# A change to a kernel

A Trainium2 kernel in Tile. Each change is traced through the code before it is run; then its result is given, and at the end why.

## The inputs

From the reference program:

~~~python
D_MODEL = 2048
BATCH = 1
SEQ = 256
DEPTH = 1
HEAD_DIM = 128
N_HEADS_DIFF = 6
N_HEADS_MOBA = 4
N_HEADS_DIL = 6
N_SELF_HEADS = N_HEADS_DIFF + N_HEADS_MOBA + N_HEADS_DIL
W_DIFF = N_HEADS_DIFF * HEAD_DIM
W_MOBA = N_HEADS_MOBA * HEAD_DIM
W_DIL = N_HEADS_DIL * HEAD_DIM
MIX_WIDTH = W_DIFF + W_MOBA + W_DIL
DIFF_QK_DIM = HEAD_DIM // 2
Q_BLOCK = 128
MOBA_BLOCK = 256
MOBA_TOPK = 3
MOBA_Q_CHUNK = 64
DIL_PAIRS = ((128, 1), (512, 4), (2048, 16))
DIL_BLOCK = 128
N_BUCKETS = 32
REL_MAX_DIST = 2048
N_MEM = 256
N_MEM_HEADS = 4
MEM_WIDTH = N_MEM_HEADS * HEAD_DIM
D_FF = 5632
CONV_WIDTH = 3
NORM_EPS = 1e-6
NEG_INF = -1e30
kernel_name = 'hybrid_diff_moba_dilated_trunk'
_drawn_inputs = setup_inputs
def setup_inputs(seed: int = 0) -> dict:
    key = jax.random.key(seed)
    ks = jax.random.split(key, 19)
    f32 = jnp.float32
    def w(k, shape, fan_in):
        return jax.random.normal(k, shape, f32) * fan_in ** -0.5
    def gain(k, shape):
        return 1.0 + 0.02 * jax.random.normal(k, shape, f32)
    return {
        'x': jax.random.normal(ks[0], (BATCH, SEQ, D_MODEL), f32),
        'mem': jax.random.normal(ks[1], (BATCH, N_MEM, D_MODEL), f32),
        'w_in': w(ks[2], (DEPTH, D_MODEL, 3 * MIX_WIDTH), D_MODEL),
        'w_out': w(ks[3], (DEPTH, MIX_WIDTH, D_MODEL), MIX_WIDTH),
        'g_mix': gain(ks[4], (DEPTH, D_MODEL)),
        'diff_lambda': 0.1 * jax.random.normal(ks[5], (DEPTH, 4, DIFF_QK_DIM), f32),
        'diff_subln': gain(ks[6], (DEPTH, HEAD_DIM)),
        'rel_bias_table': 0.3 * jax.random.normal(ks[7], (N_BUCKETS, N_SELF_HEADS), f32),
        'g_cross': gain(ks[8], (DEPTH, D_MODEL)),
        'g_mem': gain(ks[9], (DEPTH, D_MODEL)),
        'w_cq': w(ks[10], (DEPTH, D_MODEL, MEM_WIDTH), D_MODEL),
        'w_ckv': w(ks[11], (DEPTH, D_MODEL, 2 * MEM_WIDTH), D_MODEL),
        'w_co': w(ks[12], (DEPTH, MEM_WIDTH, D_MODEL), MEM_WIDTH),
        'g_ffn': gain(ks[13], (DEPTH, D_MODEL)),
        'w_up': w(ks[14], (DEPTH, D_MODEL, 2 * D_FF), D_MODEL),
        'conv_w': w(ks[15], (DEPTH, CONV_WIDTH, D_FF), CONV_WIDTH),
        'conv_b': 0.01 * jax.random.normal(ks[16], (DEPTH, D_FF), f32),
        'w_down': w(ks[17], (DEPTH, D_FF, D_MODEL), D_FF),
        'g_final': gain(ks[18], (D_MODEL,)),
    }
def setup_inputs(seed=0):
    import zlib
    import numpy as np
    out = dict(_drawn_inputs(seed))
    spreads = {}
    factors = {'g_mix': 3.32,
     'diff_subln': 5.417,
     'g_cross': 8.0,
     'g_mem': 8.0,
     'g_ffn': 4.043,
     'conv_b': 28.277,
     'g_final': 8.083}
    for name, (base, spread) in spreads.items():
        noise = np.random.default_rng([zlib.crc32(name.encode()), seed]).standard_normal(out[name].shape)
        drawn = base * np.exp(spread * noise) if base else spread * noise
        out[name] = __import__('jax').numpy.asarray(drawn.astype(out[name].dtype))
    for name, factor in factors.items():
        out[name] = (out[name] * factor).astype(out[name].dtype)
    return out
~~~

## The kernel

This version passes the check below.

~~~python
import math
from contextlib import ExitStack
import numpy as np
import concourse.bass as bass
import concourse.tile as tile
from concourse import mybir
from concourse.masks import make_identity
from concourse._compat import with_exitstack
F32 = mybir.dt.float32
F32R = mybir.dt.float32r
AF = mybir.ActivationFunctionType
ALU = mybir.AluOpType
AX = mybir.AxisListType
P = 128
D = 2048
S = 256
NT = 2
KD = D // P
HA, HB, HC = 6, 4, 6
NH = HA + HB + HC
DFF = 5632
KF = DFF // P
CW = 3
NMH = 4
MW = NMH * P
NBUCK = 32
EPS = 1e-6
NEG = -1.0e30
LAM_INIT = 0.8 - 0.6 * math.exp(-0.3 * 0)
HALF = 1024
NRAW = 4
NSPLIT = 5
LEAD = 4
NACC = 5
MIX, MEM, CROSS, FFN = range(4)
GCOLS = 128
BUCKET_AT = list(range(17)) + [22, 30, 40, 54, 73, 99, 134, 182, 246]
RL = 384
def bias_constants():
    dist = 255 - np.arange(RL)
    bucket = np.searchsorted(np.array(BUCKET_AT), np.maximum(dist, 0), side="right") - 1
    onehot = np.zeros((NBUCK, RL), np.float32)
    onehot[bucket, np.arange(RL)] = dist >= 0
    add = np.full((NH, RL), NEG, np.float32)
    add[: HA + HB, dist >= 0] = 0.0
    times = (dist <= 128).astype(int) + (dist % 4 == 0) + (dist % 16 == 0)
    seen = (dist >= 0) & (times > 0)
    add[HA + HB :, seen] = np.log(times[seen].astype(np.float64)).astype(np.float32)
    return onehot, add
@with_exitstack
def trunk(ctx, tc, x, mem, w_in, w_out, diff_lambda, rel_bias_table, w_cq, w_ckv, w_co, w_up, conv, w_down,
          g_final, onehot, biasadd, out):
    nc = tc.nc
    PE, DVE, ACT, POOL, SP = nc.tensor, nc.vector, nc.scalar, nc.gpsimd, nc.sync
    PSUM = bass.MemoryType.PSUM
    cst = ctx.enter_context(tc.tile_pool(name="cst", bufs=1))
    wpool = ctx.enter_context(tc.tile_pool(name="wpool", bufs=1))
    tmp = ctx.enter_context(tc.tile_pool(name="tmp", bufs=1))
    buf0 = ctx.enter_context(tc.tile_pool(name="buf0", bufs=1))
    psum = ctx.enter_context(tc.tile_pool(name="psum", bufs=1, space=PSUM))
    dram = ctx.enter_context(tc.tile_pool(name="dram", bufs=1, space=bass.MemoryType.DRAM))
    att_ctx = ExitStack()
    buf1 = att_ctx.enter_context(tc.tile_pool(name="buf1", bufs=1))
    head_ctx = ExitStack()
    pools = {"att": head_ctx.enter_context(tc.tile_pool(name="heads", bufs=1))}
    ctx.enter_context(tc.manual_schedule())
    def acc_tile():
        return psum.tile([P, 512], F32, tag="acc", name="acc", bufs=NACC)
    def at_tile():
        return psum.tile([P, 512], F32, tag="at", name="at", bufs=8 - NACC)
    turn = [0]
    def any_tile():
        turn[0] += 1
        return (acc_tile if turn[0] % 8 < NACC else at_tile)()
    def small(n, name, bufs=4):
        return tmp.tile([P, n], F32, tag=f"sm_{name}", name=name, bufs=bufs)
    class Piece:
        def __init__(self, srcs, mm, extra=None):
            self.srcs, self.mm, self.extra = srcs, mm, extra
            self.raw = None
            self.parts = [None, None]
    pieces = []
    def wsrc(w, row0, nk, col0, ncol):
        pitch = w.shape[-1]
        return bass.AP(tensor=w.tensor, offset=w.offset + row0 * pitch + col0,
                       ap=[[pitch, P], [P * pitch, nk], [1, ncol]])
    def new_raw(p):
        if p.raw is None:
            p.raw = wpool.tile([P, 2 * HALF], F32, tag="raw", name="raw", bufs=NRAW)
    def load(p):
        new_raw(p)
        at = 0
        for src in p.srcs:
            n = 1
            for _, c in src.ap[1:]:
                n *= c
            dst = p.raw[:, at:at + n]
            if len(src.ap) == 3:
                dst = dst.rearrange("p (k n) -> p k n", k=src.ap[1][1])
            SP.dma_start(dst, src)
            at += n
        assert at == 2 * HALF
    def load_half(p, h):
        new_raw(p)
        src = p.srcs[0]
        k = src.ap[1][1] // 2
        half = bass.AP(tensor=src.tensor, offset=src.offset + h * k * src.ap[1][0],
                       ap=[list(src.ap[0]), [src.ap[1][0], k], list(src.ap[2])])
        SP.dma_start(p.raw[:, h * HALF:(h + 1) * HALF].rearrange("p (k n) -> p k n", k=k), half)
    def split_hi(p, h):
        hi = wpool.tile([P, HALF], F32R, tag="hi", name="hi", bufs=NSPLIT)
        lo = wpool.tile([P, HALF], F32R, tag="lo", name="lo", bufs=NSPLIT)
        ACT.copy(hi, p.raw[:, h * HALF:(h + 1) * HALF])
        p.parts[h] = (hi, lo)
        if p.extra is not None and h == 0:
            p.extra[0]()
    def split_lo(p, h):
        hi, lo = p.parts[h]
        DVE.tensor_tensor(lo, p.raw[:, h * HALF:(h + 1) * HALF], hi.bitcast(F32), op=ALU.subtract)
        if p.extra is not None and h == 0:
            p.extra[1]()
    pre, post = {}, {}
    def before(i, f):
        pre.setdefault(i, []).append(f)
    def after(i, f):
        post.setdefault(i, []).append(f)
    def now():
        return 2 * len(pieces)
    cur = [0]
    xin = cst.tile([P, GCOLS + KD * S], F32, name="xin")
    gT = xin[:, :4 * KD + 1]
    subg = gT[:, 4 * KD:]
    xT = xin[:, GCOLS:].rearrange("p (k n) -> p k n", k=KD)
    mhalf = cst.tile([P, 1], F32, name="mhalf")
    POOL.memset(mhalf, -0.5)
    ones = cst.tile([P, 1], F32, name="ones")
    POOL.memset(ones, 1.0)
    ident = cst.tile([P, P], F32, name="ident")
    make_identity(nc, ident)
    def rstd_of(ss, n, width, r=None):
        ms = small(width, f"ms{width}")
        DVE.tensor_scalar(ms, ss, 1.0 / n, EPS, op0=ALU.mult, op1=ALU.add)
        if r is None:
            r = small(width, f"rstd{width}")
        POOL.tensor_tensor(r, ms, mhalf.to_broadcast([P, width]) if width > 1 else mhalf, op=ALU.pow)
        return r
    def high(src, g, dst, k):
        ACT.activation(dst()[:, k, :S], src, AF.Copy, scale=gT[:, g * KD + k:g * KD + k + 1])
    def low(src, g, dst, k):
        DVE.scalar_tensor_tensor(dst()[:, k, S:], src, gT[:, g * KD + k:g * KD + k + 1], dst()[:, k, :S].bitcast(F32),
                                 op0=ALU.mult, op1=ALU.subtract)
    def put(i, src, g, dst, k):
        for j in range(2):
            after(i, lambda j=j: high(src(k + j), g, dst, k + j))
            before(i + 1, lambda j=j: low(src(k + j), g, dst, k + j))
    def xblock(k):
        return xT[:, k, :]
    rcol, rrow = {}, {}
    squares = {}
    def square_part(i, key, c, src):
        st = {}
        def square():
            tag, bufs = ("v", 2) if key == "x" else ("sq", 1) if c else ("sqsum", 2)
            st["t"] = t = pools["att"].tile([P, NT, 512], F32, tag=tag, name="sq", bufs=bufs).rearrange("p t n -> p (t n)")
            if not c:
                squares[key] = t
            ACT.activation(t, src(), AF.Square)
        after(i, square)
        if c:
            before(i + 1, lambda: DVE.tensor_tensor(squares[key], squares[key], st["t"], op=ALU.add))
    def norm_factors(i, key):
        st = {}
        def fold():
            q = squares[key]
            for n in (2 * S, S):
                DVE.tensor_tensor(q[:, :n], q[:, :n], q[:, n:2 * n], op=ALU.add)
        def total():
            st["s"] = at_tile()
            for t in range(NT):
                PE.matmul(st["s"][:, t:t + 1], squares[key][:, t * P:(t + 1) * P], ones, start=True, stop=True)
        def column():
            rcol[key] = tmp.tile([P, 2], F32, name=f"rcol_{key}")
            rstd_of(st["s"][:, :2], D, 2, rcol[key])
        def turn():
            st["p"] = at_tile()
            for t in range(NT):
                PE.matmul(st["p"][:, t * P:(t + 1) * P], rcol[key][:, t:t + 1].to_broadcast([P, P]), ident,
                          start=True, stop=True)
        def row():
            rrow[key] = tmp.tile([P, S], F32, tag="rrow", name="rrow", bufs=2)
            ACT.copy(rrow[key], st["p"][:, :S])
        before(i, fold)
        after(i, total)
        before(i + 1, column)
        after(i + 2, turn)
        after(i + 3, row)
    def square_sum(src, acc, n=512):
        junk = tmp.tile([P, 512], mybir.dt.bfloat16, tag="junk", name="junk", bufs=1)
        ACT.activation(junk[:, :n], src, AF.Square, accum_out=acc)
    def sources(w, ks, col0, ncol):
        srcs, at = [], 0
        while at < len(ks):
            n = 1
            while at + n < len(ks) and ks[at + n] == ks[at] + n:
                n += 1
            srcs.append(wsrc(w, ks[at] * P, n, col0, ncol))
            at += n
        return srcs
    def wstat_chunk(w, col0, src, evac, korder=tuple(range(KD)), bank=acc_tile, wide=True):
        accs = [None] * 4
        last = len(korder) // 4 - 1
        def mm(pi):
            def f(p, h):
                hi, lo = (a.rearrange("p (k n) -> p k n", k=2) for a in p.parts[h])
                if pi == 0 and h == 0:
                    accs[:] = [bank() for _ in range(4)]
                def high(n, j):
                    i = 4 * pi + 2 * h + j
                    w, x = hi[:, j, n * P:(n + 1) * P], src()[:, korder[i], :]
                    if wide:
                        PE.matmul(accs[n], w, x, start=(i == 0), stop=False)
                    else:
                        PE.matmul(accs[n][:, :S], w, x[:, :S], start=(i == 0), stop=False)
                        PE.matmul(accs[n][:, :S], w, x[:, S:], start=False, stop=False)
                def low(n, j):
                    i = 4 * pi + 2 * h + j
                    PE.matmul(accs[n][:, :S], lo[:, j, n * P:(n + 1) * P], src()[:, korder[i], :S], start=False,
                              stop=(i == len(korder) - 1))
                if cur[0] <= 2:
                    for f in (high, low):
                        for j in range(2):
                            for n in range(4):
                                f(n, j)
                    return
                for n in range(4):
                    for j in range(2):
                        high(n, j)
                        low(n, j)
                    if pi == last and h == 1:
                        evac(n, accs[n])
            return f
        for pi in range(last + 1):
            pieces.append(Piece(sources(w, korder[4 * pi:4 * pi + 4], col0, 512), mm(pi)))
    def astat_chunk(w, col0, ncol, src, evac, korder):
        accs = [None] * NT
        nk = 2 * HALF // ncol
        nkh = nk // 2
        last = len(korder) // nk - 1
        def mm(pi):
            def f(p, h):
                hi, lo = (a.rearrange("p (k n) -> p k n", k=nkh) for a in p.parts[h])
                for t in range(NT):
                    if pi == 0 and h == 0:
                        accs[t] = acc_tile()
                    o = accs[t][:, :ncol]
                    for j in range(nkh):
                        i = nk * pi + nkh * h + j
                        k = korder[i]
                        xh = src()[:, k, t * P:(t + 1) * P]
                        xl = src()[:, k, S + t * P:S + (t + 1) * P]
                        PE.matmul(o, xh, hi[:, j, :], start=(i == 0), stop=False)
                        PE.matmul(o, xh, lo[:, j, :], start=False, stop=False)
                        PE.matmul(o, xl, hi[:, j, :], start=False, stop=(i == len(korder) - 1))
                    if pi == last and h == 1:
                        evac(t, o)
            return f
        for pi in range(last + 1):
            pieces.append(Piece(sources(w, korder[pi * nk:(pi + 1) * nk], col0, ncol), mm(pi)))
    def merge(a):
        t = tmp.tile([P, S], F32, tag="mg", name="mg", bufs=4)
        ACT.copy(t, a[:, S:])
        DVE.tensor_tensor(t, a[:, :S], t, op=ALU.add)
        return t
    def turned(a):
        return a.rearrange("p (t n) -> p t n", t=2)[:, :, ::-1]
    def merge_to(n, place, a, scale, key, wait=0, order=lambda a: a):
        m = merge(a)
        before(cur[0] + 1 + wait + n // 2,
               lambda: DVE.scalar_tensor_tensor(place(), order(m), scale, order(rrow[key]), op0=ALU.mult,
                                                op1=ALU.mult))
    def high_low(hi, lo, x, scale=1.0):
        ACT.activation(hi, x, AF.Copy, scale=scale)
        DVE.scalar_tensor_tensor(lo, x, scale, hi.bitcast(F32), op0=ALU.mult, op1=ALU.subtract)
    qT, kT, vN = {}, {}, {}
    hT = {}
    mixed = {}
    cross = {}
    lam = small(1, "lam", 1)
    bias_dram = dram.tile([NH, RL], F32, name="bias_dram")
    BT = {}
    def load_bias(h):
        BT[h] = pools["att"].tile([P, S], F32, tag="bias", name="bias", bufs=4)
        src = bass.AP(tensor=bias_dram.tensor, offset=bias_dram.offset + h * RL, ap=[[1, P], [1, S]])
        SP.dma_start(BT[h], src)
    def store_high(h, dst, o, scale=1.0):
        ACT.activation(dst[:, h, :S], o, AF.Copy, scale=scale)
    def store_low(h, dst, o, scale=1.0):
        DVE.scalar_tensor_tensor(dst[:, h, S:], o, scale, dst[:, h, :S].bitcast(F32), op0=ALU.mult,
                                 op1=ALU.subtract)
    SEG = (slice(0, P), slice(P, 3 * P))
    def products(out, a, b, first=True, last=True):
        for i, (u, w) in enumerate(((0, 0), (0, 1), (1, 0))):
            PE.matmul(out, a[u], b[w], start=first and i == 0, stop=last and i == 2)
    def spare(n):
        return mixed["t"][:, HA + 2 * (n % 2):HA + 2 * (n % 2) + 2, :]
    def parts_high(n, h):
        for j, x in enumerate((qT[h], kT[h])):
            o = P * (1 - j)
            ACT.copy(spare(n)[:, j, o:S], x[:, o:])
    def parts_low(n, h):
        for j, x in enumerate((qT[h], kT[h])):
            o = P * (1 - j)
            DVE.tensor_tensor(spare(n)[:, j, S + o:], x[:, o:], spare(n)[:, j, o:S].bitcast(F32),
                              op=ALU.subtract)
    def scores(n, h, lo=0, hi=P):
        sp = at_tile()
        PE.matmul(sp[:, SEG[0]], qT[h][lo:hi, :P], kT[h][lo:hi, :P], start=True, stop=True)
        w = spare(n)[lo:hi]
        products(sp[:, SEG[1]], [w[:, 0, u * S + P:(u + 1) * S] for u in range(2)],
                 [w[:, 1, u * S:(u + 1) * S] for u in range(2)])
        return sp
    def biased(sp, b, nm):
        s = pools["att"].tile([P, RL], F32, tag="s", name="s", bufs=3)
        m = small(2, "m")
        for t, bt in enumerate((b[:, P:], b)):
            DVE.tensor_tensor_reduce(out=s[:, SEG[t]], in0=sp[:, SEG[t]], in1=bt, scale=1.0, scalar=-3.0e38,
                                     op0=ALU.add, op1=ALU.max, accum_out=m[:, t:t + 1])
        DVE.tensor_scalar_mul(nm, m, -1.0)
        return s
    def exps(s, nm, l):
        for t in range(2):
            ACT.activation(s[:, SEG[t]], s[:, SEG[t]], AF.Exp, bias=nm[:, t:t + 1], accum_out=l[:, t:t + 1])
    def transposed(s):
        pt = at_tile()
        for j in range(3):
            PE.transpose(pt[:, j * P:(j + 1) * P], s[:, j * P:(j + 1) * P], ident)
        return pt
    def copied(pt):
        t = pools["att"].tile([P, RL], F32, tag="pt", name="pt", bufs=4)
        ACT.copy(t.rearrange("p (j n) -> p j n", j=3), pt[:, :3 * P].rearrange("p (j n) -> p j n", j=3)[:, :, ::-1])
        return t
    def set_in(st, key, f):
        st[key] = f()
    def plain_head(i, n, h, v, vcol, ipv=0):
        st = {}
        def softmax():
            st["nm"], st["l"] = small(2, "nm"), small(2, "l2")
            st["s"] = biased(st["sp"], BT[h], st["nm"])
        def normal():
            r = small(2, "r2")
            DVE.reciprocal(r, st["l"])
            for t in range(2):
                DVE.tensor_scalar_mul(st["s"][:, SEG[t]], st["s"][:, SEG[t]], r[:, t:t + 1])
        def pv():
            pt, vv = st["pt"], vN[v]
            st["o"] = o = at_tile()
            c = slice(vcol * P, (vcol + 1) * P)
            PE.matmul(o[:, :S], vv[:, 0, c], pt[:, :S], start=True, stop=False)
            PE.matmul(o[:, P:S], vv[:, 1, c], pt[:, S:3 * P], start=False, stop=True)
        after(i - 1, lambda: parts_high(n, h))
        before(i, lambda: parts_low(n, h))
        after(i, lambda: set_in(st, "sp", lambda: scores(n, h)))
        before(i + 1, softmax)
        after(i + 1, lambda: exps(st["s"], st["nm"], st["l"]))
        before(i + 2, normal)
        after(i + 3, lambda: set_in(st, "tp", lambda: transposed(st["s"])))
        after(i + 4, lambda: set_in(st, "pt", lambda: copied(st["tp"])))
        j = max(i + 5, ipv)
        after(j, pv)
        after(j + 1, lambda: store_high(h, mixed["t"], st["o"][:, :S]))
        before(j + 2, lambda: store_low(h, mixed["t"], st["o"][:, :S]))
    def diff_head(i, n, h, v, vcol):
        st = {}
        def score():
            st["sp"] = [scores(n, h, 64 * c, 64 * c + 64) for c in range(2)]
        def softmax():
            st["nm"], st["l"] = small(4, "nm4"), small(4, "l4")
            st["s"] = [biased(st["sp"][c], BT[h], st["nm"][:, 2 * c:2 * c + 2]) for c in range(2)]
        def exp():
            for c in range(2):
                exps(st["s"][c], st["nm"][:, 2 * c:2 * c + 2], st["l"][:, 2 * c:2 * c + 2])
        def normal():
            r, rl = small(4, "r4"), small(2, "rl")
            DVE.reciprocal(r, st["l"])
            DVE.tensor_scalar_mul(rl, r[:, 2:], lam)
            s0, s1 = st["s"]
            for t in range(2):
                DVE.tensor_scalar_mul(s1[:, SEG[t]], s1[:, SEG[t]], rl[:, t:t + 1])
            for t in range(2):
                DVE.scalar_tensor_tensor(s0[:, SEG[t]], s0[:, SEG[t]], r[:, t:t + 1], s1[:, SEG[t]],
                                         op0=ALU.mult, op1=ALU.subtract)
        def pv():
            pt, vv = st["pt"], vN[v]
            st["o"] = o = at_tile()
            c = slice(vcol * P, (vcol + 1) * P)
            PE.matmul(o[:, :P], pt[:, :P], vv[:, 0, c], start=True, stop=True)
            PE.matmul(o[:, P:S], pt[:, P:S], vv[:, 0, c], start=True, stop=False)
            PE.matmul(o[:, P:S], pt[:, S:3 * P], vv[:, 1, c], start=False, stop=True)
        def square():
            st["ss"] = small(2, "ss2")
            for t in range(2):
                square_sum(st["o"][:, t * P:(t + 1) * P], st["ss"][:, t:t + 1], P)
        def factor():
            st["r"] = rstd_of(st["ss"], P, 2)
        def subnorm():
            st["on"] = pools["att"].tile([P, S], F32, tag="on", name="on", bufs=2)
            for t in range(2):
                DVE.tensor_scalar_mul(st["on"][:, t * P:(t + 1) * P], st["o"][:, t * P:(t + 1) * P],
                                      st["r"][:, t:t + 1])
        def turn():
            st["ot"] = at_tile()
            for t in range(2):
                PE.transpose(st["ot"][:, t * P:(t + 1) * P], st["on"][:, t * P:(t + 1) * P], ident)
        after(i - 1, lambda: parts_high(n, h))
        before(i, lambda: parts_low(n, h))
        after(i, score)
        before(i + 1, softmax)
        after(i + 1, exp)
        before(i + 2, normal)
        after(i + 3, lambda: set_in(st, "tp", lambda: transposed(st["s"][0])))
        after(i + 4, lambda: set_in(st, "pt", lambda: copied(st["tp"])))
        after(i + 5, pv)
        after(i + 6, square)
        before(i + 7, factor)
        before(i + 8, subnorm)
        after(i + 9, turn)
        after(i + 10, lambda: store_high(h, mixed["t"], st["ot"][:, :S], subg))
        before(i + 11, lambda: store_low(h, mixed["t"], st["ot"][:, :S], subg))
    def cross_head(i, h, ipv):
        st = {}
        def score():
            st["sp"] = sp = (acc_tile if h % 2 else at_tile)()
            q, k = qT["x", h], kT["x", h]
            for t in range(2):
                products(sp[:, t * S:(t + 1) * S], [q[:, u, t * P:(t + 1) * P] for u in range(2)],
                         [k[:, u, :] for u in range(2)])
        def maxima():
            m, st["nm"] = small(2, "m"), small(2, "nm")
            DVE.tensor_reduce(m, st["sp"].rearrange("p (t n) -> p t n", t=2), axis=AX.X, op=ALU.max)
            DVE.tensor_scalar_mul(st["nm"], m, -1.0)
        def exp():
            st["s"] = pools["att"].tile([P, 512], F32, tag="s", name="s", bufs=3)
            st["l"] = small(2, "l2")
            for t in range(2):
                sl = slice(t * S, (t + 1) * S)
                ACT.activation(st["s"][:, sl], st["sp"][:, sl], AF.Exp, bias=st["nm"][:, t:t + 1],
                               accum_out=st["l"][:, t:t + 1])
        def normal():
            r = small(2, "r2")
            DVE.reciprocal(r, st["l"])
            for t in range(2):
                sl = slice(t * S, (t + 1) * S)
                DVE.tensor_scalar_mul(st["s"][:, sl], st["s"][:, sl], r[:, t:t + 1])
        def turn():
            st["tp"] = (acc_tile if h % 2 else at_tile)()
            for t in range(2):
                for kb in range(2):
                    PE.transpose(st["tp"][:, (2 * kb + t) * P:(2 * kb + t + 1) * P],
                                 st["s"][:, (2 * t + kb) * P:(2 * t + kb + 1) * P], ident)
        pt = [lambda u=u: cross["t"][:, NMH + 2 * h + u, :] for u in range(2)]
        def low():
            DVE.tensor_tensor(pt[1](), st["tp"], pt[0]().bitcast(F32), op=ALU.subtract)
        def pv():
            vv = [cross["t"][:, 3 * NMH + 2 * u:3 * NMH + 2 * u + 2, h * P:(h + 1) * P] for u in range(2)]
            st["o"] = o = at_tile()
            for kb in range(2):
                products(o[:, :S], [x[:, kb, :] for x in vv], [x()[:, kb * S:(kb + 1) * S] for x in pt],
                         kb == 0, kb == 1)
            high_low(cross["t"][:, h, :S], cross["t"][:, h, S:], o[:, :S])
        after(i, score)
        before(i + 1, maxima)
        after(i + 1, exp)
        before(i + 2, normal)
        after(i + 2, turn)
        after(i + 3, lambda: ACT.copy(pt[0](), st["tp"]))
        before(i + 4, low)
        after(ipv, pv)
    def group(col0, nheads, h0, tag, qscale):
        def put(dst, h, scale):
            def f(n, a):
                dst[h] = t = pools["att"].tile([P, S], F32, tag="qk", name="qk", bufs=16)
                late = 6 if cur[0] < KD // 2 else 0
                if dst is qT:
                    merge_to(n, lambda: t.rearrange("p (t n) -> p t n", t=2), a, scale, "x", late, turned)
                else:
                    merge_to(n, lambda: t, a, scale, "x", late)
            return f
        puts = [put(qT, h0 + i, qscale) for i in range(nheads)] + [put(kT, h0 + i, 1.0) for i in range(nheads)]
        for c in range(2 * nheads // 4):
            wstat_chunk(w_in, col0 + c * 512, lambda: hT["h"], lambda n, a, c=c: puts[4 * c + n](n, a))
        vcol = col0 + 2 * nheads * P
        done = 0
        while done < nheads * P:
            ncol = min(512, nheads * P - done)
            key = (tag, done // 512)
            def evac(t, o, key=key, ncol=ncol):
                if t == 0:
                    vN[key] = pools["att"].tile([P, NT, 512], F32, tag="v", name="v", bufs=2)
                ACT.activation(vN[key][:, t, :ncol], o, AF.Copy, scale=rcol["x"][:, t:t + 1])
            astat_chunk(w_in, vcol + done, ncol, lambda: hT["h"], evac, list(range(KD)))
            done += ncol
    A0, B0, C0 = 0, 3 * HA * P, 3 * (HA + HB) * P
    group(A0, HA, 0, "A", 64 ** -0.5)
    startA = now()
    group(C0, HC, HA + HB, "C", P ** -0.5)
    startC = now()
    group(B0, HB, HA, "B", P ** -0.5)
    startB = now() - 8
    order = []
    for h in range(HA):
        i = startA + (0, 6, 11, 17, 22, 28)[h]
        order.append((i, h))
        diff_head(i, h, h, ("A", h // 4), h % 4)
    for j in range(HC):
        order.append((startC + 3 * j, HA + HB + j))
        plain_head(startC + 3 * j, HA + j, HA + HB + j, ("C", j // 4), j % 4)
    for j in range(HB):
        i = startB + (1, 3, 4, 6)[j]
        order.append((i, HA + j))
        plain_head(i, HA + HC + j, HA + j, ("B", 0), j, startB + 8)
    for i, h in order:
        after(i - 6, lambda h=h: load_bias(h))
    def add_out(c, wide=True):
        def evac(n, a):
            xk = xT[:, 4 * c + n, :]
            if wide:
                DVE.tensor_tensor(xk, a[:, S:], xk, op=ALU.add)
            DVE.tensor_tensor(xk, a[:, :S], xk, op=ALU.add)
        return evac
    def xpart(c):
        return xT[:, 4 * c:4 * c + 4, :].rearrange("p k n -> p (k n)")
    korder = list(range(HA)) + list(range(HA + HB, NH)) + list(range(HA, HA + HB))
    wstat_chunk(w_out, 0, lambda: mixed["t"], add_out(0), korder)
    memdone = now()
    for c in range(1, 4):
        wstat_chunk(w_out, c * 512, lambda: mixed["t"], add_out(c), korder)
    memx = {}
    def load_mem(i):
        memx[i] = pools["att"].tile([P, 4, S], F32, tag="mem", name="memx", bufs=1)
        SP.dma_start(memx[i], mem[:, 4 * i:4 * i + 4, :])
    def new_mem():
        hT["mem"] = buf0.tile([P, KD, 2 * S], F32R, tag="hT", name="hT")
    def open_cross():
        head_ctx.close()
        pools.update(att=att_ctx.enter_context(tc.tile_pool(name="cross", bufs=1)))
    after(memdone - 1, open_cross)
    after(memdone - 1, lambda: load_mem(0))
    before(memdone, new_mem)
    for i in range(4):
        at = memdone + 2 + 6 * i
        for c in range(2):
            put(at + c, lambda k, i=i: memx[i][:, k - 4 * i, :], MEM, lambda: hT["mem"], 4 * i + 2 * c)
        square_part(at + 1, "mem", i, lambda i=i: memx[i].rearrange("p k n -> p (k n)"))
        if i:
            after(at - 3, lambda i=i: load_mem(i))
    startX = now()
    norm_factors(memdone + 23, "mem")
    for c in range(4):
        square_part(memdone + 8 * c, "x1", c, lambda c=c: xpart(c))
    norm_factors(startX + 2, "x1")
    wstat_chunk(w_ckv, 0, lambda: hT["mem"], lambda n, a: put_qk(kT, n, a, 1.0, "mem"))
    def put_qk(dst, n, a, scale, key):
        m = merge(a)
        i = cur[0] + 1 + n // 2
        dst["x", n] = w = pools["att"].tile([P, 2, S], F32R, tag="qk", name="qk", bufs=2 * NMH)
        before(i, lambda: DVE.scalar_tensor_tensor(m, m, scale, rrow[key], op0=ALU.mult, op1=ALU.mult))
        after(i, lambda: ACT.copy(w[:, 0, :], m))
        before(i + 1, lambda: DVE.tensor_tensor(w[:, 1, :], m, w[:, 0, :].bitcast(F32), op=ALU.subtract))
    def new_h1():
        hT["h1"] = buf1.tile([P, KD, 2 * S], F32R, tag="hT", name="hT")
    before(startX, new_h1)
    for i in range(8):
        put(startX + i, xblock, CROSS, lambda: hT["h1"], 2 * i)
    wstat_chunk(w_cq, 0, lambda: hT["h1"], lambda n, a: put_qk(qT, n, a, P ** -0.5, "x1"))
    startV = now()
    def new_cross():
        cross["t"] = buf1.tile([P, KD, 2 * S], F32R, tag="hT", name="hT")
    def evac_v(u):
        def f(t, o):
            hi, lo = (cross["t"][:, 3 * NMH + 2 * w + t, u * S:(u + 1) * S] for w in range(2))
            high_low(hi, lo, o, rcol["mem"][:, t:t + 1])
        return f
    before(startV + 1, new_cross)
    for u in range(2):
        astat_chunk(w_ckv, MW + u * S, S, lambda: hT["mem"], evac_v(u), list(range(KD)))
    for h in range(NMH):
        cross_head(startV + (1, 1, 2, 2)[h], h, startV + (5, 6, 7, 7)[h])
    startO = now()
    for c in range(4):
        wstat_chunk(w_co, c * 512, lambda: cross["t"], add_out(c, False), list(range(NMH)), wide=False)
    startF = now()
    ffn = {}
    def new_h2():
        hT["h2"] = buf0.tile([P, KD, 2 * S], F32R, tag="hT", name="hT")
    before(startO + 1, new_h2)
    for c in range(8):
        put(startO + 2 + c, xblock, FFN, lambda: hT["h2"], 2 * c)
    for c in range(4):
        square_part(startO + 2 * c + 3, "x2", c, lambda c=c: xpart(c))
    def open_ffn():
        att_ctx.close()
        f = ctx.enter_context(tc.tile_pool(name="ffn", bufs=1))
        ffn["p"] = f
        ffn["a"] = f.tile([P, KF, S], F32, name="a")
    after(startF + 6, open_ffn)
    norm_factors(startF + 3, "x2")
    gate = {}
    def evac_g(c, n, a):
        m = merge(a)
        k = 4 * c + n
        def conv():
            DVE.tensor_tensor(m, m, rrow["x2"], op=ALU.mult)
            gate[k] = y = ffn["p"].tile([P, S], F32, tag="y", name="y", bufs=6)
            DVE.tensor_scalar(y, m, convT[:, k, CW - 1:CW], convT[:, k, CW:CW + 1], op0=ALU.mult, op1=ALU.add)
            for j in range(1, CW):
                DVE.scalar_tensor_tensor(y[:, j:], m[:, :S - j], convT[:, k, CW - 1 - j:CW - j], y[:, j:],
                                         op0=ALU.mult, op1=ALU.add)
        before(cur[0] + 1 + n, conv)
        after(cur[0] + 1 + n, lambda: ACT.activation(gate[k], gate[k], AF.Silu))
    def evac_u(c, n, a):
        m = merge(a)
        k = 4 * c + n
        def gated():
            DVE.tensor_tensor(m, m, rrow["x2"], op=ALU.mult)
            DVE.tensor_tensor(ffn["a"][:, k, :], m, gate.pop(k), op=ALU.mult)
        before(cur[0] + 1 + n, gated)
    for c in range(DFF // 512):
        wstat_chunk(w_up, c * 512, lambda: hT["h2"], lambda n, a, c=c: evac_g(c, n, a),
                    bank=any_tile)
        wstat_chunk(w_up, DFF + c * 512, lambda: hT["h2"], lambda n, a, c=c: evac_u(c, n, a),
                    bank=any_tile)
    def turn_back(i, c):
        st = []
        def turn():
            for t in range(NT):
                st.append(any_tile())
                for j in range(4):
                    PE.transpose(st[t][:, j * P:(j + 1) * P], xT[:, 4 * c + j, t * P:(t + 1) * P], ident)
        def back():
            for t in range(NT):
                ACT.copy(xtok(t, c), st[t])
        after(i, turn)
        after(i + 1, back)
    def xtok(t, c):
        return xT[:, 4 * c + 2 * t:4 * c + 2 * t + 2, :].rearrange("p k n -> p (k n)")
    for c in range(4):
        turn_back(startF + 20 + 8 * c, c)
    outs = {}
    parts = {}
    TAIL = 2
    def a_high(k):
        f = ffn["p"]
        hi = f.tile([P, S], F32R, tag="ah", name="ah", bufs=4)
        lo = f.tile([P, S], F32R, tag="al", name="al", bufs=4)
        ACT.copy(hi, ffn["a"][:, k, :])
        parts[k] = hi, lo
    def a_low(k):
        hi, lo = parts[k]
        DVE.tensor_tensor(lo, ffn["a"][:, k, :], hi.bitcast(F32), op=ALU.subtract)
    def down_mm(p, k, h, t, n):
        hi, lo = p.parts[h]
        ah, al = (a[:, t * P:(t + 1) * P] for a in parts[k])
        o = outs[t, 2 * h + n]
        wh, wl = hi[:, n * 512:(n + 1) * 512], lo[:, n * 512:(n + 1) * 512]
        PE.matmul(o, ah, wh, start=(k == 0), stop=False)
        PE.matmul(o, ah, wl, start=False, stop=False)
        PE.matmul(o, al, wh, start=False, stop=(k == KF - 1))
    ss3 = small(8, "ss3", 1)
    fin = {}
    def finish(n, t, og, r):
        col = slice(n * 512, (n + 1) * 512)
        if t and n % 2:
            DVE.scalar_tensor_tensor(og[:, col], xtok(t, n), r, gfin["t"][:, col], op0=ALU.mult, op1=ALU.mult)
        elif t or n < 2:
            ACT.activation(og[:, col], og[:, col], AF.Copy, scale=r)
        else:
            (DVE, POOL)[n - 2].tensor_scalar_mul(og[:, col], og[:, col], r)
        SP.dma_start(out[t * P:(t + 1) * P, col], og[:, col])
    def down(k):
        def f(p, h):
            if k == 0 and h == 0:
                for t in range(NT):
                    for n in range(4):
                        outs[t, n] = any_tile()
            fin[k] = p
            if k < KF - TAIL:
                for t in range(NT):
                    for n in range(2):
                        down_mm(p, k, h, t, n)
            elif k == KF - 1 and h == 1:
                done = None
                for t in range(NT):
                    og = wpool.tile([P, 2 * HALF], F32, tag="raw", name="raw", bufs=NRAW)
                    ms = small(2, "msf")
                    ss = ss3[:, 4 * t:4 * t + 4]
                    for n in range(4):
                        for kk in range(KF - TAIL, KF):
                            down_mm(fin[kk], kk, n // 2, t, n % 2)
                        col = slice(n * 512, (n + 1) * 512)
                        xc = xtok(t, n)
                        DVE.tensor_tensor(xc, outs[t, n], xc, op=ALU.add)
                        square_sum(xc, ss[:, n:n + 1])
                        if done:
                            for m in ((3, 0, 1), (2,), (), ())[n]:
                                finish(m, *done)
                        gains = ((), (0,), (), (2,)) if t else ((0,), (1,), (2,), (3,))
                        for m in gains[n]:
                            col = slice(m * 512, (m + 1) * 512)
                            DVE.tensor_tensor(og[:, col], xtok(t, m), gfin["t"][:, col], op=ALU.mult)
                    DVE.reduce_sum(ms[:, 0:1], ss[:, :3], axis=AX.X)
                    DVE.tensor_scalar(ms[:, 0:1], ms[:, 0:1], 1.0 / D, EPS, op0=ALU.mult, op1=ALU.add)
                    DVE.scalar_tensor_tensor(ms[:, 1:2], ss[:, 3:4], 1.0 / D, ms[:, 0:1], op0=ALU.mult, op1=ALU.add)
                    r = small(1, "rfin")
                    POOL.tensor_tensor(r, ms[:, 1:2], mhalf, op=ALU.pow)
                    done = t, og, r
                for n in range(4):
                    finish(n, *done)
        return f
    for k in range(KF):
        src = bass.AP(tensor=w_down.tensor, offset=w_down.offset + k * P * D, ap=[[D, P], [1, D]])
        pieces.append(Piece([src], down(k), (lambda k=k: a_high(k), lambda k=k: a_low(k))))
    gfin = {}
    def load_final():
        gfin["t"] = ffn["p"].tile([P, D], F32, name="gfin")
        SP.dma_start(gfin["t"], bass.AP(tensor=g_final.tensor, offset=g_final.offset, ap=[[0, P], [1, D]]))
    after(startF + 10, load_final)
    def load_x(a, n):
        c = slice(GCOLS + a * S if a else 0, GCOLS + (a + n) * S)
        SP.dma_start(xin[:, c], x[:, c])
    def load_block(eng, p, k):
        new_raw(p)
        src = p.srcs[0]
        eng.dma_start(p.raw[:, k * 512:(k + 1) * 512],
                      bass.AP(tensor=src.tensor, offset=src.offset + k * src.ap[1][0],
                              ap=[list(src.ap[0]), list(src.ap[2])]))
    load_x(0, 2)
    load_block(ACT, pieces[0], 0)
    load_block(SP, pieces[0], 1)
    ACT.copy(small(1, "first", 1), mhalf)
    load_x(2, 2)
    load_half(pieces[0], 1)
    load_x(4, 2)
    load_half(pieces[1], 0)
    load_x(6, 2)
    load_half(pieces[1], 1)
    load_x(8, 4)
    load_half(pieces[2], 0)
    load_half(pieces[2], 1)
    load_x(12, 4)
    hold = wpool.tile([P, 2 * HALF], F32, tag="raw", name="raw", bufs=NRAW)
    POOL.memset(hold[:, :1], 0.0)
    before(8, lambda: DVE.tensor_copy(small(1, "held", 1), hold[:, :1]))
    warm = acc_tile()
    for _ in range(24):
        PE.transpose(warm[:, :P], ident, ident)
    hT["h"] = buf0.tile([P, KD, 2 * S], F32R, tag="hT", name="hT")
    def put_x(k):
        for f in (high, low):
            for j in range(2):
                f(xblock(k + j), MIX, lambda: hT["h"], k + j)
    def split(i):
        split_hi(pieces[i // 2], i % 2)
        split_lo(pieces[i // 2], i % 2)
    put_x(0)
    p = pieces[0]
    p.parts[0] = hi, lo = [wpool.tile([P, HALF], F32R, tag=t, name=t, bufs=NSPLIT) for t in ("hi", "lo")]
    for j in range(2):
        c = slice(j * 512, (j + 1) * 512)
        ACT.copy(hi[:, c], p.raw[:, c])
        DVE.tensor_tensor(lo[:, c], p.raw[:, c], hi[:, c].bitcast(F32), op=ALU.subtract)
    put_x(2)
    split(1)
    load(pieces[3])
    nload = 4
    for i in range(6):
        after(i, lambda i=i: (put_x(2 * i + 4), split(i + 2)))
    for c in range(4):
        square_part(c + 5, "x", c, lambda c=c: xpart(c))
    norm_factors(10, "x")
    mixed["t"] = buf1.tile([P, KD, 2 * S], F32R, tag="hT", name="hT")
    table = cst.tile([NBUCK, NH], F32, name="table")
    convT = cst.tile([P, KF, CW + 1], F32, name="convT")
    oh = pools["att"].tile([P, RL], F32, tag="s", name="s", bufs=3)[:NBUCK]
    badd = pools["att"].tile([P, RL], F32, tag="s", name="s", bufs=3)[:NH]
    lp = pools["att"].tile([P, S], F32, tag="on", name="on", bufs=2).rearrange("p (a b) -> p a b", a=4)
    def load_small():
        SP.dma_start(table, rel_bias_table)
        SP.dma_start(oh, onehot)
        SP.dma_start(badd, biasadd)
        SP.dma_start(lp, bass.AP(tensor=diff_lambda.tensor, offset=diff_lambda.offset, ap=[[0, P], [64, 4], [1, 64]]))
        SP.dma_start(convT, conv)
    after(6, load_small)
    def setup_small():
        DVE.tensor_scalar_mul(subg, subg, 1.0 - LAM_INIT)
        e = small(2, "lamsum", 1)
        for i in range(2):
            j = tmp.tile([P, 64], F32, tag="lj", name="lj", bufs=1)
            DVE.tensor_tensor_reduce(out=j, in0=lp[:, 2 * i, :], in1=lp[:, 2 * i + 1, :], scale=1.0, scalar=0.0,
                                     op0=ALU.mult, op1=ALU.add, accum_out=e[:, i:i + 1])
        ACT.activation(e, e, AF.Exp)
        DVE.tensor_tensor(lam, e[:, 0:1], e[:, 1:2], op=ALU.subtract)
        DVE.tensor_scalar_add(lam, lam, LAM_INIT)
        pr = at_tile()
        PE.matmul(pr[:NH, :RL], table, oh, start=True, stop=True)
        rev = pools["att"].tile([P, RL], F32, tag="s", name="s", bufs=3)[:NH]
        DVE.tensor_tensor(rev, pr[:NH, :RL], badd, op=ALU.add)
        POOL.dma_start(bias_dram, rev)
    after(15, setup_small)
    nsplit = 8
    for i in range(2 * len(pieces)):
        cur[0] = i
        new = []
        while nsplit < min(2 * len(pieces), i + 1 + LEAD if i > 2 else 0):
            while nload < len(pieces) and nload <= nsplit // 2 + NRAW - 2:
                load(pieces[nload])
                nload += 1
            new.append((pieces[nsplit // 2], nsplit % 2))
            nsplit += 1
        for p, h in new:
            split_hi(p, h)
        for f in pre.pop(i, []):
            f()
        for p, h in new:
            split_lo(p, h)
        pieces[i // 2].mm(pieces[i // 2], i % 2)
        for f in post.pop(i, []):
            f()
    assert not pre and not post, (sorted(pre), sorted(post))
def packed(a):
    return a.reshape(-1, P, a.shape[-1]).transpose(1, 0, 2)
def kernel(**inputs):
    import concourse.bacc as bacc
    from concourse.bass_utils import run_bass_kernel_spmd
    v = {name: np.asarray(a) for name, a in inputs.items()}
    gains = [packed(v[n][0][:, None])[:, :, 0] for n in ("g_mix", "g_mem", "g_cross", "g_ffn")]
    x = np.zeros((P, GCOLS + KD * S), np.float32)
    x[:, :4 * KD + 1] = np.concatenate(gains + [v["diff_subln"][0][:, None]], axis=1)
    x[:, GCOLS:] = packed(v["x"][0].T).reshape(P, -1)
    conv = packed(np.concatenate([v["conv_w"][0], v["conv_b"]], axis=0).T)
    onehot, add = bias_constants()
    arrays = {"x": x, "mem": packed(v["mem"][0].T), "w_in": v["w_in"][0],
              "w_out": v["w_out"][0], "diff_lambda": v["diff_lambda"][0], "rel_bias_table": v["rel_bias_table"],
              "w_cq": v["w_cq"][0], "w_ckv": v["w_ckv"][0], "w_co": v["w_co"][0], "w_up": v["w_up"][0],
              "conv": conv, "w_down": v["w_down"][0], "g_final": v["g_final"], "onehot": onehot, "biasadd": add}
    arrays = {f"in_{name}": np.ascontiguousarray(a) for name, a in arrays.items()}
    nc = bacc.Bacc("TRN2", target_bir_lowering=False, num_devices=1)
    args = [nc.dram_tensor(name, a.shape, mybir.dt.from_np(a.dtype), kind="ExternalInput").ap()
            for name, a in arrays.items()]
    args.append(nc.dram_tensor("out_0", (S, D), F32, kind="ExternalOutput").ap())
    with tile.TileContext(nc) as tc:
        trunk(tc, *args)
    r = run_bass_kernel_spmd(nc, [arrays], core_ids=[0])
    return np.asarray(r.results[0]["out_0"]).reshape(1, S, D)
~~~

## The check

Each version is built for the chip and then run in the instruction-level simulator with its race detector on. The run must end, and the outputs must be finite and agree with the reference within bounds. A version can fail by a data race, a semaphore race, a deadlock, NaN or inf, wrong values, a read of memory that it has not written, or a refusal by the build. The simulator fills memory that was never written with NaN and refuses most reads of bytes that still belong to an earlier tile. Tile gives a tile its slot at its first write; tiles of one tag take their slots in the order in which the code first writes them, while other ready work may be reordered; a deadlock over slots is found when the kernel is built.

## Change 1, to the kernel above

~~~diff
--- before.py
+++ after.py
@@ -312,13 +312,23 @@
             o = P * (1 - j)
             DVE.tensor_tensor(spare(n)[:, j, S + o:], x[:, o:], spare(n)[:, j, o:S].bitcast(F32),
                               op=ALU.subtract)
-    def scores(n, h, lo=0, hi=P):
-        sp = at_tile()
-        PE.matmul(sp[:, SEG[0]], qT[h][lo:hi, :P], kT[h][lo:hi, :P], start=True, stop=True)
-        w = spare(n)[lo:hi]
-        products(sp[:, SEG[1]], [w[:, 0, u * S + P:(u + 1) * S] for u in range(2)],
-                 [w[:, 1, u * S:(u + 1) * S] for u in range(2)])
-        return sp
+    def scores(n, h, rows):
+        sps = [at_tile() for _ in rows]
+        for sp, r in zip(sps, rows):
+            PE.matmul(sp[:, SEG[0]], qT[h][r, :P], kT[h][r, :P], start=True, stop=True)
+        def rest():
+            for i, (u, v) in enumerate(((0, 0), (0, 1), (1, 0))):
+                for sp, r in zip(sps, rows):
+                    w = spare(n)[r]
+                    PE.matmul(sp[:, SEG[1]], w[:, 0, u * S + P:(u + 1) * S], w[:, 1, v * S:(v + 1) * S],
+                              start=(i == 0), stop=(i == 2))
+        last.append(rest)
+        return sps
+    last = []
+    def rest_of_scores():
+        for f in last:
+            f()
+        last.clear()
     def biased(sp, b, nm):
         s = pools["att"].tile([P, RL], F32, tag="s", name="s", bufs=3)
         m = small(2, "m")
@@ -341,7 +351,7 @@
         return t
     def set_in(st, key, f):
         st[key] = f()
-    def plain_head(i, n, h, v, vcol, ipv=0):
+    def plain_head(i, itr, ipv, n, h, v, vcol):
         st = {}
         def softmax():
             st["nm"], st["l"] = small(2, "nm"), small(2, "l2")
@@ -359,20 +369,20 @@
             PE.matmul(o[:, P:S], vv[:, 1, c], pt[:, S:3 * P], start=False, stop=True)
         after(i - 1, lambda: parts_high(n, h))
         before(i, lambda: parts_low(n, h))
-        after(i, lambda: set_in(st, "sp", lambda: scores(n, h)))
+        after(i, lambda: set_in(st, "sp", lambda: scores(n, h, [slice(0, P)])[0]))
         before(i + 1, softmax)
         after(i + 1, lambda: exps(st["s"], st["nm"], st["l"]))
         before(i + 2, normal)
-        after(i + 3, lambda: set_in(st, "tp", lambda: transposed(st["s"])))
-        after(i + 4, lambda: set_in(st, "pt", lambda: copied(st["tp"])))
-        j = max(i + 5, ipv)
+        after(itr, lambda: set_in(st, "tp", lambda: transposed(st["s"])))
+        after(itr + 1, lambda: set_in(st, "pt", lambda: copied(st["tp"])))
+        j = ipv
         after(j, pv)
         after(j + 1, lambda: store_high(h, mixed["t"], st["o"][:, :S]))
         before(j + 2, lambda: store_low(h, mixed["t"], st["o"][:, :S]))
     def diff_head(i, n, h, v, vcol):
         st = {}
         def score():
-            st["sp"] = [scores(n, h, 64 * c, 64 * c + 64) for c in range(2)]
+            st["sp"] = scores(n, h, [slice(0, 64), slice(64, P)])
         def softmax():
             st["nm"], st["l"] = small(4, "nm4"), small(4, "l4")
             st["s"] = [biased(st["sp"][c], BT[h], st["nm"][:, 2 * c:2 * c + 2]) for c in range(2)]
@@ -419,10 +429,10 @@
         before(i + 2, normal)
         after(i + 3, lambda: set_in(st, "tp", lambda: transposed(st["s"][0])))
         after(i + 4, lambda: set_in(st, "pt", lambda: copied(st["tp"])))
-        after(i + 5, pv)
-        after(i + 6, square)
-        before(i + 7, factor)
-        before(i + 8, subnorm)
+        after(i + 6, pv)
+        after(i + 7, square)
+        before(i + 8, factor)
+        before(i + 9, subnorm)
         after(i + 9, turn)
         after(i + 10, lambda: store_high(h, mixed["t"], st["ot"][:, :S], subg))
         before(i + 11, lambda: store_low(h, mixed["t"], st["ot"][:, :S], subg))
@@ -508,16 +518,19 @@
     startB = now() - 8
     order = []
     for h in range(HA):
-        i = startA + (0, 6, 11, 17, 22, 28)[h]
+        i = startA - 2 + 6 * h
         order.append((i, h))
         diff_head(i, h, h, ("A", h // 4), h % 4)
     for j in range(HC):
-        order.append((startC + 3 * j, HA + HB + j))
-        plain_head(startC + 3 * j, HA + j, HA + HB + j, ("C", j // 4), j % 4)
-    for j in range(HB):
-        i = startB + (1, 3, 4, 6)[j]
+        i = startC - 2 + 3 * j
+        order.append((i, HA + HB + j))
+        plain_head(i, i + 3, i + 6, HA + j, HA + HB + j, ("C", j // 4), j % 4)
+    for j, at in enumerate(((3, 5, 8), (3, 5, 9), (6, 8, 12), (6, 9, 12))):
+        i, itr, ipv = (startB + a for a in at)
         order.append((i, HA + j))
-        plain_head(i, HA + HC + j, HA + j, ("B", 0), j, startB + 8)
+        plain_head(i, itr, ipv, HA + HC + j, HA + j, ("B", 0), j)
+    for i in range(startA - 2, startB + 9):
+        after(i, rest_of_scores)
     for i, h in order:
         after(i - 6, lambda h=h: load_bias(h))
     def add_out(c, wide=True):
~~~

### Trace

1. The diff, hunk by hunk.
- Hunk 1: `scores` takes `rows`, draws one `at` tile per row range and issues the `SEG[0]` matmuls at once. The three `SEG[1]` matmuls, which read `spare(n)`, are deferred into `last` and run by `rest_of_scores`.
- Hunk 2: `plain_head` gains `itr`, and `ipv` loses its default.
- Hunk 3: plain transposes move to `itr`, the copy to `itr + 1`, `pv` to `ipv`. The diff `score` passes rows 0:64 and 64:128.
- Hunk 4: diff `pv`, `square`, `factor`, `subnorm` each move one step later; `turn` stays at `i + 9`.
- Hunk 5: new start steps for most heads, and `after(i, rest_of_scores)` over `range(startA - 2, startB + 9)`. Tags touched include `at` (3 banks), `s` (3), `pt` (4), `qk` (16), `bias` (4), `v` (2), and `spare(n)` inside `mixed["t"]`.

2. Step numbers. A `wstat_chunk` of 16 k-blocks is 4 pieces, 8 steps. An `astat_chunk` is 8 steps at 512 columns and 4 steps at 256.
- Group A: chunks 0-7, 8-15, 16-23; v 24-31, 32-35; `startA` = 36.
- Group C: 36-59; v 60-67, 68-71; `startC` = 72.
- Group B: q 72-79, k 80-87, v 88-95; `startB` = 88.
- First `w_out` chunk: 96-103; `memdone` = 104.
- Diff heads start at 34, 40, 46, 52, 58, 64; C heads at 70, 73, 76, 79, 82, 85.
- B heads (i, itr, ipv): n=12 (91, 93, 96), n=13 (91, 93, 97), n=14 (94, 96, 100), n=15 (94, 97, 100).

3. Are the deferred matmuls issued before the softmax reads them? `rest_of_scores` is appended after every head's `after(i, ...)`, so it runs last in the post of step i. The range 34..96 holds every start from 34 to 94, and `before(i + 1, softmax)` comes afterwards. `last` is bound in `trunk` before any callback runs; `wstat_chunk` and `astat_chunk` assign their own local `last`.

4. Accumulation and row tiles. In one bank, `SEG[0]` is a complete group with `start=True, stop=True`. `SEG[1]` then opens with `start=(i == 0)`. The Trainium skill's "PSUM — Partial Sum Buffer" says such a start clears the written-bits of the bank and not the data, so `SEG[0]` survives. The interleaved matmuls from rows 0:64 and 64:128 go to `sps[0]` and `sps[1]`, two live tiles in separate banks. Operand dtypes and partition ranges are those of the removed lines.

5. Does `spare(n)` overwrite a finished head? `spare` is columns 6,7 for even n and 8,9 for odd n, which are also the outputs of heads 6-9.
- Head 6 stores column 6 at post 97 and pre 98. The last even user, n=14, writes at post 93 and pre 94 and is read at post 94.
- Head 7 stores at 98/99; heads 8 and 9 at 101/102.
- `korder` positions 12,13 (columns 6,7) are read at step 102, positions 14,15 at step 103. Every store precedes its read.

6. Do two heads collide in `spare`? Heads sharing step 91 are n=12 and 13, of opposite parity; so are 14 and 15 at step 94. Same-parity reuse: n=11 is read at post 85 and n=13 writes at post 90; n=12 is read at post 91 and n=14 writes at post 93.

7. Are the inputs ready?
- kT of B: evac at step 87, and `merge_to` writes at `cur[0] + 1 + n // 2`, pre 88 and 89; first read post 90.
- kT of C: the last chunk is written at pre 60/61; first read post 69.
- `vN`: diff head 0 `pv` at 40 follows step 31. The C head 0 `pv` at 76 follows 67; heads j=4,5 at 88, 91 follow 71. B `pv` at 96 follows 95.
- `load_bias` for head 0 runs at post 28, after `setup_small` at 15.

8. Tag `v`, 2 slots, in order A0 (31), A1 (35), C0 (67), C1 (71), B0 (95).
- C0 needs A0 free: last reader is diff head 3 `pv` at 58.
- C1 is first written inside the matmul step 71 and needs A1: diff head 5 `pv` is now post 70, one step before. The margin is thin but positive.
- B0 needs C0: j=3 `pv` at 85.

9. Tag `qk`, 16 slots. Tiles 0-11 are A; C takes 12-23.
- Tiles 16,17 are written at pre 52, tiles 18,19 at pre 53, and reuse A q0-q3. q3 is last read by `score` at post 52, before pre 53.
- Tiles 20-23 (pre 60/61) reuse q4 (post 58), q5, k0, k1. q5 belongs to diff head 5, which starts at 64 and is read at posts 63 and 64, while tile 21 is written at pre 60.
- This looks like a cycle if slots rotate strictly. In the passing code head 5 also starts at 36 + 28 = 64 with the same write at pre 60, so that count cannot describe the allocator. Slots come from a free pool, and live tiles decide.

10. Step 9 redone by live count. At pre 60/61, heads 0-4 have released q and k (last read post 58), leaving 2 A tiles plus 12 C tiles, 14. At pre 53: 4 A plus 8 C. B q arrives at pre 80/81 with C j=4,5 live, 4 + 4. All fit in 16.

11. Tag `at`, 3 banks, diff phase. Head at i: scores (2) live post i to pre i+1; `tp` i+3 to i+4; `o` post i+6 to pre i+9; `ot` post i+9 to pre i+11.
- Post i+6: `o` first, then the next head's 2 scores, 3 live. The previous `ot` died at pre i+5.
- Post i+9: `ot` and the next `tp`, 2 live.
- `subnorm` at pre i+9 precedes `turn` at post i+9.

12. Tag `at`, diff to C. Plain head: `sp` to pre i+1, `tp` i+3 to i+4, `o` post ipv to pre ipv+2.
- Post 70: diff `o`, `sp` C0: 2.
- Post 73: `ot`, `tp` C0, `sp` C1: 3.
- Post 76: `o` C0, `tp` C1, `sp` C2: 3; `ot` died at pre 75. The pattern repeats at 79, 82, 85; each `o` dies two steps on.
- Post 88: `o` C4, `tp` C5: 2.

13. Tag `at`, B phase.
- Post 91: `o` C5, `sp` 12, `sp` 13: 3.
- Post 93: `o` C5 died at pre 93; `tp` 12 and 13: 2.
- Post 94, in registration order: copy 12, copy 13, then `sp` 14 and `sp` 15. Both copies are ScalarE instructions ahead in program order, needing only `pt` slots, so the banks free.
- Post 96: `o` 12, `tp` 14.
- Post 97: store 12, `o` 13 (third bank), copy 14, then `tp` 15 into the bank that copy frees: 3.
- Post 98: copy 15. Post 100: `o` 14 and 15, with 12 and 13 dead at pre 98 and 99.

14. Smaller tags.
- `s` (3): diff heads hold 2 from pre i+1 to post i+3. C heads hold one each. Heads 12,13 hold from pre 92 to post 93, heads 14,15 from pre 95.
- `pt` (4): at post 98, 14 and 15 are live; at post 97, at most 3.
- `bias` (4): post 85 loads heads 6,7 beside C5, 3 live. At post 88 heads 8,9 make 4, since C5 died at pre 86.
- `small` tags hold at most two heads against 4 slots.
- The last use of the `heads` pool is post 100, before `open_cross` at post 103.

15. Weighing. No read precedes its write and no tag exceeds its slots. The riskiest new places are the full `at` tag at posts 94 and 97, closed by `after(itr + 1, ... copied(st["tp"]))` being registered ahead of the next allocation, and the `v` reuse at step 71, closed by `after(i + 6, pv)` landing at 70. A slot deadlock at build is the residual risk. The forecast is a pass.

Verdict before the run: it passes the check (chance of passing: 85 in 100).

### Result

The version passed the check.

## Why change 1 passed

A near version deadlocked:

~~~text
DeadlockException: Deadlock detected!
Tile v_2289 (needed by I-2290, InstActivation from kernel.py::509) is waiting for a slot of tag 'v' (without tag= or offset=, a tile's tag is its name) of pool 'heads' (bufs=2); all of that tag's slots are held by v_1068, v_2137.
Tile acc_2317 (needed by I-2330, InstMatmult from kernel.py::221) is waiting for a slot of tag 'acc' (without tag= or offset=, a tile's tag is its name) of pool 'psum' (bufs=5); all of that tag's slots are held by acc_2173, acc_2186, acc_2314, acc_2315, acc_2316.
[cut]
~~~

From that version to this one:

~~~diff
--- before.py
+++ after.py
@@ -519,16 +519,16 @@
     order = []
     for h in range(HA):
-        i = startA + 6 * h
+        i = startA - 2 + 6 * h
         order.append((i, h))
         diff_head(i, h, h, ("A", h // 4), h % 4)
     for j in range(HC):
-        i = startC + 3 * j
+        i = startC - 2 + 3 * j
         order.append((i, HA + HB + j))
         plain_head(i, i + 3, i + 6, HA + j, HA + HB + j, ("C", j // 4), j % 4)
-    for j, at in enumerate(((2, 5, 8), (2, 5, 9), (6, 8, 12), (6, 9, 12))):
+    for j, at in enumerate(((3, 5, 8), (3, 5, 9), (6, 8, 12), (6, 9, 12))):
         i, itr, ipv = (startB + a for a in at)
         order.append((i, HA + j))
         plain_head(i, itr, ipv, HA + HC + j, HA + j, ("B", 0), j)
-    for i in range(startA, startB + 9):
+    for i in range(startA - 2, startB + 9):
         after(i, rest_of_scores)
     for i, h in order:
~~~

The place most open to failure is tag `v` (`bufs=2`). The second value tile of group C is first written by `ACT.activation(vN[key][:, t, :ncol], ...)` inside step 71, and needs the slot of A's second tile, last read by `pv` of diff head 5. The change moved `pv` to `after(i + 6, pv)`; `i = startA - 2 + 6 * h` puts head 5 at 64 and its `pv` at post 70, ahead of step 71.

The near version had `i = startA + 6 * h`: head 5 at 66, `pv` at post 72. The message shows `v_2289` waiting on `v_1068` and `v_2137`, likely A's second and C's first tile. Its activation cannot drain the two step-71 accumulators, likely `acc_2173` and `acc_2186`. Step 72 opens a chunk needing four `acc` banks of five; three are granted and `acc_2317` waits. The `pv` that frees `v` stands behind those matmuls, and `tc.manual_schedule()` makes TensorE issue its instructions in the order written.

The rule, from the code and the message: a slot's last reader must not queue behind work that waits for that slot. The build found the cycle, so no program reached a chip. No run with only one of the shifted starts is shown.

The trace in hindsight. Step 8 decided it: `pv` at 70 against the write at 71. It did not trace the cycle through `acc`, and its list omits the four earlier `square_part` tiles of tag `v` for key `"x"`, all last read by post 10.

Step 14 is false in "diff heads hold 2 from pre i+1 to post i+3": `s1` is last read in `normal` at pre i+2, so one tile lives to post i+3. The overcount is harmless. Step 3 is false in "it runs last in the post of step i": the `load_bias` callbacks are registered after `rest_of_scores` and run behind it, as at post 34. This too is harmless, since the deferred matmuls still follow `scores` and precede the softmax.

Steps 9 and 10 rested on free-pool allocation of `qk`, inferred from the passing kernel, not from printed allocator lines. The build raising no deadlock settles that doubt, and the full `at` tag at posts 94 and 97.

To carry over. When a change moves a head's last reader of a pooled tile to a later step, compare that step with the first write of the tile that reuses the slot. Check also whether TensorE work queued ahead of that reader needs PSUM banks that the blocked write must drain.
